# Feed-forward seven-product scheme: fifth product moved to the split low/high bank layout, with the copies, sums and counters around it

A Trainium2 kernel in raw Bass, reviewed for correctness before it was run.

## The reference

~~~python
import math
import jax, jax.numpy as jnp
from jax import lax
import numpy as np
D_MODEL = 1024
BATCH = 1
SEQ = 512
DEPTH = 2
N_MEM = 256
NORM_EPS = 1e-6
ROPE_THETA = 500000.0
HEAD_DIM = 64
ROT_DIM = HEAD_DIM // 4
BLOCK = 128
LRU_WIDTH = D_MODEL
LRU_HEADS = 4
LRU_HEAD_DIM = LRU_WIDTH // LRU_HEADS
CONV_WIDTH = 4
LRU_C = 8.0
B_HEADS = 8
B_WIDTH = B_HEADS * HEAD_DIM
DILATED_PATTERN = ((128, 1), (512, 4), (2048, 16))
C_HEADS = 16
C_KV_HEADS = 2
C_WINDOW = 128
C_Q_WIDTH = C_HEADS * HEAD_DIM
C_KV_WIDTH = C_KV_HEADS * HEAD_DIM
C_QKV = C_Q_WIDTH + 2 * C_KV_WIDTH
XA_HEADS = 4
XA_HEAD_DIM = 128
XA_WIDTH = XA_HEADS * XA_HEAD_DIM
D_FF = -(-8 * D_MODEL // (3 * 256)) * 256
AB_IN = 2 * LRU_WIDTH + 3 * B_WIDTH
AB_SPLITS = (LRU_WIDTH, 2 * LRU_WIDTH, 2 * LRU_WIDTH + B_WIDTH, 2 * LRU_WIDTH + 2 * B_WIDTH)
AB_OUT = LRU_WIDTH + B_WIDTH
N_EVEN = (DEPTH + 1) // 2
N_ODD = DEPTH // 2
NEG = -1e30
kernel_name = "hybrid_rglru_dilated_swa_sink_block"
def rms_norm(x, g):
    xf = x.astype(jnp.float32)
    xf = xf * lax.rsqrt(jnp.mean(xf * xf, axis=-1, keepdims=True) + NORM_EPS)
    return (xf * g.astype(jnp.float32)).astype(x.dtype)
def rope_tables(L):
    inv = ROPE_THETA ** (-jnp.arange(0, ROT_DIM, 2, dtype=jnp.float32) / ROT_DIM)
    ang = jnp.arange(L, dtype=jnp.float32)[:, None] * inv[None, :]
    return jnp.cos(ang), jnp.sin(ang)
def partial_rope(x, cos, sin):
    half = ROT_DIM // 2
    cos = cos.astype(x.dtype)
    sin = sin.astype(x.dtype)
    x1 = x[..., :half]
    x2 = x[..., half:ROT_DIM]
    return jnp.concatenate([x1 * cos - x2 * sin, x2 * cos + x1 * sin, x[..., ROT_DIM:]], axis=-1)
def banded_attention(q, k, v, max_dist, sinks=None):
    Bsz, Hq, L, hd = q.shape
    Hkv = k.shape[1]
    G = Hq // Hkv
    nb = -(-L // BLOCK)
    Lp = nb * BLOCK
    pad = ((0, 0), (0, 0), (0, Lp - L), (0, 0))
    qb = jnp.pad(q, pad).reshape(Bsz, Hkv, G, nb, BLOCK, hd)
    kb = jnp.pad(k, pad).reshape(Bsz, Hkv, nb, BLOCK, hd)
    vb = jnp.pad(v, pad).reshape(Bsz, Hkv, nb, BLOCK, hd)
    def band(t):
        prev = jnp.pad(t, ((0, 0), (0, 0), (1, 0), (0, 0), (0, 0)))[:, :, :nb]
        return jnp.concatenate([prev, t], axis=3)
    kband, vband = band(kb), band(vb)
    s = jnp.einsum('bhgnqd,bhnkd->bhgnqk', qb, kband).astype(jnp.float32) * (hd ** -0.5)
    blk = jnp.arange(nb)[:, None, None]
    qpos = blk * BLOCK + jnp.arange(BLOCK)[None, :, None]
    kpos = (blk - 1) * BLOCK + jnp.arange(2 * BLOCK)[None, None, :]
    dist = qpos - kpos
    mask = (dist >= 0) & (dist <= max_dist) & (kpos >= 0)
    s = jnp.where(mask, s, NEG)
    m = jnp.max(s, axis=-1, keepdims=True)
    if sinks is not None:
        sk = sinks.astype(jnp.float32).reshape(1, Hkv, G, 1, 1, 1)
        m = jnp.maximum(m, sk)
        e = jnp.exp(s - m)
        den = jnp.sum(e, axis=-1, keepdims=True) + jnp.exp(sk - m)
    else:
        e = jnp.exp(s - m)
        den = jnp.sum(e, axis=-1, keepdims=True)
    p = e / den
    lse = (m + jnp.log(den))[..., 0]
    o = jnp.einsum('bhgnqk,bhnkd->bhgnqd', p.astype(v.dtype), vband)
    o = o.reshape(Bsz, Hq, Lp, hd)[:, :, :L]
    lse = lse.reshape(Bsz, Hq, Lp)[:, :, :L]
    return o, lse
def dilated_attention(q, k, v):
    Bsz, H, L, hd = q.shape
    outs, lses = [], []
    for window, d in DILATED_PATTERN:
        Ld = L // d
        def to_strided(t):
            return t.reshape(Bsz, H, Ld, d, hd).transpose(0, 1, 3, 2, 4).reshape(Bsz, H * d, Ld, hd)
        o, lse = banded_attention(to_strided(q), to_strided(k), to_strided(v), window // d)
        outs.append(o.reshape(Bsz, H, d, Ld, hd).transpose(0, 1, 3, 2, 4).reshape(Bsz, H, L, hd))
        lses.append(lse.reshape(Bsz, H, d, Ld).transpose(0, 1, 3, 2).reshape(Bsz, H, L))
    w = jax.nn.softmax(jnp.stack(lses, axis=0), axis=0)
    o = jnp.sum(w[..., None] * jnp.stack(outs, axis=0).astype(jnp.float32), axis=0)
    return o.astype(q.dtype)
def causal_depthwise_conv(x, w, b):
    L = x.shape[1]
    xp = jnp.pad(x, ((0, 0), (CONV_WIDTH - 1, 0), (0, 0)))
    y = b + xp[:, 0:L] * w[0]
    for tap in range(1, CONV_WIDTH):
        y = y + xp[:, tap:tap + L] * w[tap]
    return y
def block_diag_linear(x, w, b):
    Bsz, L, _ = x.shape
    xh = x.reshape(Bsz, L, LRU_HEADS, LRU_HEAD_DIM)
    y = jnp.einsum('blhi,hij->blhj', xh, w) + b
    return y.reshape(Bsz, L, LRU_WIDTH)
def rg_lru(x, wa, ba, wx, bx, lam):
    r = jax.nn.sigmoid(block_diag_linear(x, wa, ba).astype(jnp.float32))
    i = jax.nn.sigmoid(block_diag_linear(x, wx, bx).astype(jnp.float32))
    log_a = -LRU_C * r * jax.nn.softplus(-lam.astype(jnp.float32))
    a = jnp.exp(log_a)
    u = jnp.sqrt(-jnp.expm1(2.0 * log_a)) * (i * x.astype(jnp.float32))
    def combine(left, right):
        a1, b1 = left
        a2, b2 = right
        return a1 * a2, a2 * b1 + b2
    _, h = lax.associative_scan(combine, (a, u), axis=1)
    return h.astype(x.dtype)
def lru_dilated_mixer(h, cos, sin, w_in, conv_w, conv_b, wa, ba, wx, bx, lam, w_out):
    Bsz, L, _ = h.shape
    proj = h @ w_in
    x_br, y_br, q, k, v = jnp.split(proj, list(AB_SPLITS), axis=-1)
    rec = rg_lru(causal_depthwise_conv(x_br, conv_w, conv_b), wa, ba, wx, bx, lam) * jax.nn.gelu(y_br)
    def heads(t):
        return t.reshape(Bsz, L, B_HEADS, HEAD_DIM).transpose(0, 2, 1, 3)
    q = partial_rope(heads(q), cos, sin)
    k = partial_rope(heads(k), cos, sin)
    att = dilated_attention(q, k, heads(v)).transpose(0, 2, 1, 3).reshape(Bsz, L, B_WIDTH)
    return jnp.concatenate([rec, att], axis=-1) @ w_out
def swa_sink_mixer(h, cos, sin, w_qkv, b_qkv, sinks, w_out, b_out):
    Bsz, L, _ = h.shape
    proj = h @ w_qkv + b_qkv
    q, k, v = jnp.split(proj, [C_Q_WIDTH, C_Q_WIDTH + C_KV_WIDTH], axis=-1)
    q = partial_rope(q.reshape(Bsz, L, C_HEADS, HEAD_DIM).transpose(0, 2, 1, 3), cos, sin)
    k = partial_rope(k.reshape(Bsz, L, C_KV_HEADS, HEAD_DIM).transpose(0, 2, 1, 3), cos, sin)
    v = v.reshape(Bsz, L, C_KV_HEADS, HEAD_DIM).transpose(0, 2, 1, 3)
    o, _ = banded_attention(q, k, v, C_WINDOW - 1, sinks)
    return o.transpose(0, 2, 1, 3).reshape(Bsz, L, C_Q_WIDTH) @ w_out + b_out
def memory_cross_attention(h, mem_n, wq, wkv, wo):
    Bsz, L, _ = h.shape
    M = mem_n.shape[1]
    q = (h @ wq).reshape(Bsz, L, XA_HEADS, XA_HEAD_DIM)
    k, v = jnp.split(mem_n @ wkv, 2, axis=-1)
    k = k.reshape(Bsz, M, XA_HEADS, XA_HEAD_DIM)
    v = v.reshape(Bsz, M, XA_HEADS, XA_HEAD_DIM)
    s = jnp.einsum('blhd,bmhd->bhlm', q, k).astype(jnp.float32) * (XA_HEAD_DIM ** -0.5)
    p = jax.nn.softmax(s, axis=-1)
    o = jnp.einsum('bhlm,bmhd->blhd', p.astype(v.dtype), v).reshape(Bsz, L, XA_WIDTH)
    return o @ wo
def swiglu(h, w_gate_up, w_down):
    gate, up = jnp.split(h @ w_gate_up, 2, axis=-1)
    return (jax.nn.silu(gate) * up) @ w_down
def setup_inputs(seed: int = 0) -> dict:
    key = jax.random.key(seed)
    ks = jax.random.split(key, 32)
    f32 = jnp.float32
    def nrm(k, shape, fan_in):
        return jax.random.normal(k, shape, f32) * (fan_in ** -0.5)
    def gain(k, shape):
        return 1.0 + 0.02 * jax.random.normal(k, shape, f32)
    def small(k, shape):
        return 0.01 * jax.random.normal(k, shape, f32)
    a_c = jax.random.uniform(ks[8], (N_EVEN, LRU_WIDTH), f32, 0.9, 0.999)
    a0 = a_c ** (1.0 / LRU_C)
    lru_lambda = jnp.log(a0) - jnp.log1p(-a0)
    return {
        "x": jax.random.normal(ks[0], (BATCH, SEQ, D_MODEL), f32),
        "mem": jax.random.normal(ks[1], (BATCH, N_MEM, D_MODEL), f32),
        "mix_norm": gain(ks[2], (DEPTH, D_MODEL)),
        "ab_w_in": nrm(ks[3], (N_EVEN, D_MODEL, AB_IN), D_MODEL),
        "lru_conv_w": nrm(ks[4], (N_EVEN, CONV_WIDTH, LRU_WIDTH), CONV_WIDTH),
        "lru_conv_b": small(ks[5], (N_EVEN, LRU_WIDTH)),
        "lru_wa": nrm(ks[6], (N_EVEN, LRU_HEADS, LRU_HEAD_DIM, LRU_HEAD_DIM), LRU_HEAD_DIM),
        "lru_ba": small(ks[7], (N_EVEN, LRU_HEADS, LRU_HEAD_DIM)),
        "lru_wx": nrm(ks[9], (N_EVEN, LRU_HEADS, LRU_HEAD_DIM, LRU_HEAD_DIM), LRU_HEAD_DIM),
        "lru_bx": small(ks[10], (N_EVEN, LRU_HEADS, LRU_HEAD_DIM)),
        "lru_lambda": lru_lambda,
        "ab_w_out": nrm(ks[11], (N_EVEN, AB_OUT, D_MODEL), AB_OUT),
        "c_w_qkv": nrm(ks[12], (N_ODD, D_MODEL, C_QKV), D_MODEL),
        "c_b_qkv": small(ks[13], (N_ODD, C_QKV)),
        "c_sinks": 0.5 * jax.random.normal(ks[14], (N_ODD, C_HEADS), f32),
        "c_w_out": nrm(ks[15], (N_ODD, C_Q_WIDTH, D_MODEL), C_Q_WIDTH),
        "c_b_out": small(ks[16], (N_ODD, D_MODEL)),
        "xa_norm": gain(ks[17], (DEPTH, D_MODEL)),
        "xa_mem_norm": gain(ks[18], (DEPTH, D_MODEL)),
        "xa_wq": nrm(ks[19], (DEPTH, D_MODEL, XA_WIDTH), D_MODEL),
        "xa_wkv": nrm(ks[20], (DEPTH, D_MODEL, 2 * XA_WIDTH), D_MODEL),
        "xa_wo": nrm(ks[21], (DEPTH, XA_WIDTH, D_MODEL), XA_WIDTH),
        "ffn_norm": gain(ks[22], (DEPTH, D_MODEL)),
        "ffn_w_gate_up": nrm(ks[23], (DEPTH, D_MODEL, 2 * D_FF), D_MODEL),
        "ffn_w_down": nrm(ks[24], (DEPTH, D_FF, D_MODEL), D_FF),
        "final_norm": gain(ks[25], (D_MODEL,)),
    }
def reference(x, mem, mix_norm, ab_w_in, lru_conv_w, lru_conv_b, lru_wa, lru_ba, lru_wx, lru_bx,
              lru_lambda, ab_w_out, c_w_qkv, c_b_qkv, c_sinks, c_w_out, c_b_out, xa_norm,
              xa_mem_norm, xa_wq, xa_wkv, xa_wo, ffn_norm, ffn_w_gate_up, ffn_w_down, final_norm):
    cos, sin = rope_tables(x.shape[1])
    h = x
    for layer in range(DEPTH):
        j = layer // 2
        hn = rms_norm(h, mix_norm[layer])
        if layer % 2 == 0:
            h = h + lru_dilated_mixer(hn, cos, sin, ab_w_in[j], lru_conv_w[j], lru_conv_b[j],
                                      lru_wa[j], lru_ba[j], lru_wx[j], lru_bx[j], lru_lambda[j],
                                      ab_w_out[j])
        else:
            h = h + swa_sink_mixer(hn, cos, sin, c_w_qkv[j], c_b_qkv[j], c_sinks[j],
                                   c_w_out[j], c_b_out[j])
        h = h + memory_cross_attention(rms_norm(h, xa_norm[layer]), rms_norm(mem, xa_mem_norm[layer]),
                                       xa_wq[layer], xa_wkv[layer], xa_wo[layer])
        h = h + swiglu(rms_norm(h, ffn_norm[layer]), ffn_w_gate_up[layer], ffn_w_down[layer])
    return rms_norm(h, final_norm)
_drawn_inputs = setup_inputs
def setup_inputs(seed=0):
    import zlib
    import numpy as np
    out = dict(_drawn_inputs(seed))
    spreads = {}
    factors = {'mix_norm': 4.425,
     'lru_ba': 8.0,
     'lru_bx': 8.0,
     'c_b_qkv': 6.196,
     'c_sinks': 24.403,
     'c_b_out': 18.15,
     'xa_norm': 8.0,
     'xa_mem_norm': 8.0,
     'ffn_norm': 2.81,
     'final_norm': 7.865}
    for name, (base, spread) in spreads.items():
        noise = np.random.default_rng([zlib.crc32(name.encode()), seed]).standard_normal(out[name].shape)
        drawn = base * np.exp(spread * noise) if base else spread * noise
        out[name] = __import__('jax').numpy.asarray(drawn.astype(out[name].dtype))
    for name, factor in factors.items():
        out[name] = (out[name] * factor).astype(out[name].dtype)
    return out
~~~

## The kernel before

This version passed the check below.

Parts that the change does not touch are left out, as marked.

~~~python
import concourse.bass as bass
from concourse import mybir
from contextlib import ExitStack
F32 = mybir.dt.float32
F32R = mybir.dt.float32r
ALU = mybir.AluOpType
ACT = mybir.ActivationFunctionType
AX = mybir.AxisListType
P = 128
T = 512
D = 1024
DB = D // P
TB = T // P
M = 256
MB = M // P
LRU_HEADS = 4
B_HEADS = 8
C_HEADS = 16
HD = 64
XH = 4
D_FF = 2816
EPS = 1e-6
LRU_C = 8.0
CONV = 4
NEG = -1e30
BANK = 512
SLOTS = 4
CHUNK = (12, 10)
PLAIN = 3
QUADS = (CHUNK[0] - 2 * PLAIN, CHUNK[1])
PAIRS0 = {(0, 0): PLAIN, (0, 1): CHUNK[0] // 2, (1, 0): 11 + PLAIN, (1, 1): 11 + CHUNK[0] // 2}
QUAD0 = {(0, 0): 0, (0, 1): QUADS[0], (1, 0): sum(QUADS), (1, 1): sum(QUADS) + QUADS[0]}
QHALF = T // 2
Z_SLOT = {1: 0, 2: 2, 3: 7, 4: 3, 5: 4, 6: 5, 7: 6}
Z_HIGHS = (1, 2, 4, 5, 6, 7, 3)
APART = (1, 2, 3, 4, 6, 7)
Z_STEP = {slot: 2 if slot in [Z_SLOT[i] for i in APART] else 1 for slot in range(8)}
Z_UNIT = {slot: 4 * sum(Z_STEP[before] for before in range(slot)) for slot in range(8)}
Z_HIGH_UNIT = {i: 4 * sum(Z_STEP.values()) + 4 * j for j, i in enumerate(i for i in Z_SLOT if i not in APART)}
Z_LOWS = (1, 5, 2, 6, 3, 7, 4)
KIND_SLOT = {1: 0, 5: 1, 2: 2, 6: 3, 3: 4, 7: 5, 4: 6}
STAGES = [("in_x", 2, 4), ("in_q", 1, 4), ("gates", 4, 1), ("in_k", 1, 4),
          ("in_v", 1, 4), ("mixer", 2, 6), ("out0", 2, 6)]
for _l in (0, 1):
    if _l:
        STAGES += [("qkv_q0", 1, 4), ("qkv_kv", 1, 2), ("window", 2, 4), ("out1", 2, 4)]
    STAGES += [(f"xq{_l}", 1, 4), (f"xattn{_l}", 2, 2), (f"xo{_l}", 2, 2),
               (f"up{_l}0", PLAIN, 4), (f"quads{_l}0", QUADS[0], 0), (f"down{_l}0", 2, CHUNK[0] // 2),
# ... lines 49 to 55 left out
UNITS = _u
# ... lines 57 to 62 left out
LAST_BY_TOKEN = 3
OUT0_ROWS = (4, 0, 1, 2, 3, 5)
STEPS, Y_UNITS = 12, 8
PAIRS, Q_UNITS = C_HEADS // 2, 4
PACKS = ((0, 1, 2, 8), (3, 4, 5), (6, 7))
PACK0 = 64
SPREAD1 = (PACK0 + 176, PACK0 + 48, 32)
ROT = HD // 4
NORMS = ("mix0", "xa0", "ffn0", "mix1", "xa1", "ffn1")
NORM = {n: i for i, n in enumerate(NORMS)}
SPLIT = {n: i for i, n in enumerate(("ffn0", "mix1", "ffn1"))}
COL = {}
# ... lines 75 to 80 left out
NCOL = _c
FIRST_TURN = {1: 2, 3: 3, 5: 4}
WARM = 9
FIRST_UNITS = 6
QUARTERS = 4
def split_turns(second, end):
    if end - second == 2:
        return {-1: end, 2: end + 1, 3: end + 2, 5: end + 3, 7: end + 4, DB: end + 6}
    return {-1: second + 3, 0: min(second + 4, end + 2), 1: min(second + 5, end + 2), 2: min(second + 6, end + 2),
            3: end + 2, 5: end + 3, 7: end + 4, DB: end + 6}
def counts(lead, window, last=None):
    table, value = {}, 0
    for l in (0, 1):
        for c in (0, 1):
            order = [(0, i) for i in lead]
            for n in range(QUADS[c]):
                in_order = last if last and n + 1 == QUADS[c] else window
                order += [(n + later, i) for later, i in in_order if n + later < QUADS[c] and (n + later, i) not in order]
            for n, i in order:
                value += 1
                table[QUAD0[l, c] + n, i] = value
    return table
DONE = counts((1,), ((0, 5), (0, 6), (0, 2), (0, 3), (0, 7), (1, 1), (0, 4)), ((0, 5), (0, 6), (0, 2), (0, 7), (0, 3), (0, 4)))
SUMMED = counts((1, 2, 4, 3), ((1, 1), (1, 2), (1, 4), (1, 3)))
HIGH = counts((1, 5, 2, 6, 3, 7), ((0, 3), (1, 1), (0, 7), (0, 4), (1, 5), (1, 2), (1, 6)))
LOW = counts((1, 5, 2, 6, 3, 7), ((0, 6), (1, 1), (0, 3), (0, 7), (0, 4), (1, 5), (1, 2)))
COPIED = counts(("zero", "c1"), ((0, "c5"), (0, "u2"), (0, "u2d"), (0, "u3"), (1, "zero"), (1, "c1")))
def xattn_plan():
    return dict(scores=[(i, 0, M, M * i) for i in range(TB)], reduces=[(0, TB, M)], probs=[(M * i, M) for i in range(TB)],
                turns=[(M * i + P * j, BANK * j + P * i) for j in range(MB) for i in range(TB)],
                t_width=MB * BANK, values=[(j, BANK * j, 0, T, j == 0) for j in range(MB)], width=TB * M)
def window_plan():
    chunks = ((0, 1), (2, 3))
    first = [max(i - 1, 0) for i in range(TB)]
    wide = [P * (i - first[i] + 1) for i in range(TB)]
    start = [sum(wide[:i]) for i in range(TB)]
    blocks = [[(i, j, start[i] + P * (j - first[i])) for i in c for j in range(first[i], i + 1)] for c in chunks]
    return dict(chunks=chunks, first=first, wide=wide, start=start, base=[start[c[0]] for c in chunks], blocks=blocks,
                c_wide=[P * len(b) for b in blocks], width=sum(wide))
# ... lines 120 to 125 left out
def trunk(nc, x, mem, w_in, w_gates, w_out0, w_qkv, w_out1, xa_wq, xa_wkv, xa_wo, w_gate_up, w_down,
          vectors, gains, mask0, mask1, rope_cos, rope_sin, identity, out):
    ctx = ExitStack()
    with ctx:
# ... lines 130 to 181 left out
        mv = at("mv", [P, MB, 512], F32, z_mv)
        gate_i = at("gate_i", [P, 2, T], F32, z_mk)
        lru_d = at("lru_d", [P, 4, T], F32, z_mk)
        y_in = at("y_in", [P, 2, T], F32, z_mv)
        zf_hi, zf_lo = f_hi[:, 4:12, :], f_lo[:, 4:12, :]
        zq = at("zq", [P, 60, QHALF], F32, z_zh)
        zq_r = at("zq_r", [P, 60, QHALF], F32R, z_zh)
        quad_raw = at("quad_raw", [P, SLOTS, 4, 2 * P], F32, z_raw)
        quad_raw_lo = at("quad_raw_lo", [P, SLOTS, 4, 2 * P], F32R, z_raw)
        quad_hi = at("quad_hi", [P, 8, 4, P], F32R, z_wh)
        quad_v = at("quad_v", [P, 2, 4, 4, P], F32, z_x)
        quad_v_lo = at("quad_v_lo", [P, 2, 4, 4, P], F32R, z_x)
        copied = at("copied", [P, 2, QHALF], F32, z_mv)
        apart = at("apart", [P, 2, QHALF], F32, z_mv + 2048)
        gain = at("gain", [P, D], F32, z_y + 8192)
        row_sq = at("row_sq", [P, 2 * TB, BANK], F32, z_zh)
        y_out = at("y_out", [P, TB, D], F32, z_zl)
        sq = at("sq", [P, 2, T], F32, z_const)
        acc = at("acc", [P, T], F32, z_const + 4096)
        rstd = at("rstd", [P, T], F32, z_const + 6144)
        ident = at("ident", [P, P], F32, z_const + 8192)
        ones_r = at("ones_r", [P, P], F32R, z_const + 8704)
        ones = ones_r[:].bitcast(F32)
        vec = at("vec", [P, NCOL], F32, z_const + 9216)
        z_small = z_const + 9216 + (4 * NCOL + 31) // 32 * 32
        small = at("small", [P, 8 * 8], F32, z_small)
# ... lines 208 to 218 left out
        ps = ctx.enter_context(nc.psum_tensor("ps", [P, 8, BANK], F32))
        flat = ps[:, :, :].rearrange("p b n -> p (b n)")
        def bank(group, m):
            return (group % 2) * 4 + m
        def quad_block(q, i, j, lo=False):
            return (quad_raw_lo if lo else quad_raw)[:, 2 * (q % 2) + i - 1, :, P * (j - 1):P * j]
        def kind_full(q, i):
# ... lines 226 to 230 left out
        def kind_lo(q, i):
# ... lines 232 to 235 left out
            return quad_v_lo[:, q % 2, {5: 0, 6: 1, 7: 2, 4: 3}[i]]
        def kind_hi(i):
            return quad_hi[:, KIND_SLOT[i]]
        def home(g, n, i, side=0):
            return ps[:, bank(g + n, i), QHALF * side:QHALF * side + QHALF]
        def bank_pair(g, n, i, side=0):
            return ps[:, bank(g + n, i):bank(g + n, i) + 2, QHALF * side:QHALF * side + QHALF]
        def low_and_high(i, k):
            u = Z_UNIT[Z_SLOT[i]] + 2 * k
            return zq_r[:, u:u + 2, :]
        def z_rows(i):
            step = 2 if i in APART else 1
            lo = Z_UNIT[Z_SLOT[i]]
            hi = lo + 1 if i in APART else Z_HIGH_UNIT[i]
            return slice(lo, lo + 3 * step + 1, step), slice(hi, hi + 3 * step + 1, step)
        def halves(tile):
            return tile.rearrange("p (a n) -> p a n", a=2)
        def runs():
            return [(l, c) for l in (0, 1) for c in (0, 1)]
        AFTER_RUN = {UNIT0[f"down{l}{c}"] + j: (QUAD0[l, c] + QUADS[c], j) for l, c in runs() for j in range(SLOTS)}
# ... lines 256 to 265 left out
        def sem(name):
            return ctx.enter_context(nc.semaphore(name))
# ... lines 268 to 326 left out
        ATTN = {}
# ... lines 328 to 634 left out
        def _(pe):
            def product(o, half, kk, c0, c1, rhi, rlo, start, stop, unit_starts):
                whi, wlo = w_hi[:, half, kk, c0:c1], w_lo[:, half, kk, c0:c1]
                ins = pe.matmul(o, whi, rhi, start=start, stop=False)
# ... lines 639 to 642 left out
            def group(g_static, g, u0_static, u0, units, rhs, done, n=T, before=None, hook=None, first=0, last=None,
                      attention_told=False, only=False, hook_at=None, hooks={}):
                for j in range(first, units if last is None else last):
# ... lines 646 to 648 left out
                    if j == 0:
                        if g_static >= 2:
                            pe.wait_ge(s_free[g_static % 2], 4 * (g_static // 2) + (g - g_static) * 2)
                    pe.wait_ge(s_lo, u0 + j + 1)
                    half = (u0_static + j) % SLOTS
# ... lines 654 to 694 left out
            def stage(name, units, rhs, done, ready=None, norm=None, first=0):
# ... lines 696 to 720 left out
                else:
                    for s in range(rest):
                        group(at_g + s, at_g + s, at_u + units * s, at_u + units * s, units, rhs, done)
            def ahead(name, units, rhs, done, ready, told=True):
                g0, u0 = GROUP0[name], UNIT0[name]
                return lambda j: group(g0, g0, u0, u0, units, rhs, done, before=ready, first=j, last=j + 1,
                                       attention_told=told)
            def norm_sum(norm, g):
                if norm in SPLIT:
                    pe.wait_ge(s_acl, SPLIT[norm] + 1)
                else:
                    pe.wait_ge(s_acc, NORM[norm] + 1)
                pe.wait_ge(s_free[g % 2], free_needed(g))
                if norm[:2] == "xa":
                    for t in range(TB):
# ... lines 736 to 739 left out
                pe.matmul(ps[:, bank(g, 3), :], ones_r[:], acc_hi[:], start=True, stop=False)
                pe.matmul(ps[:, bank(g, 3), :], ones_r[:], acc_lo[:], start=False, stop=True).then_inc(s_sum, 1)
            g_sum = GROUP0["in_x"] + 1
            def token_sums():
# ... lines 744 to 748 left out
            def token_rows():
                pe.wait_ge(s_diag, TB)
                pe.matmul(ps[:, bank(g_sum, 3), :], ones[:], acc[:], start=True, stop=True).then_inc(s_sum, 1)
            def memory_sum(norm, g):
                pe.wait_ge(s_ms, 5)
                pe.wait_ge(s_free[g % 2], free_needed(g))
                pe.matmul(ps[:, bank(g, 2), 0:M], ones[:], mem_rstd[:], start=True, stop=True)
                for t in range(MB):
# ... lines 757 to 763 left out
            def zf(k):
                return zf_hi[:, k, :], zf_lo[:, k, :]
            def quad_high_ready(l, q, i):
                if q == QUAD0[l, 0]:
                    pe.wait_ge(s_zql, 7 * l + Z_LOWS.index(i) + 1)
                pe.wait_ge(s_wh, HIGH[q, i])
            def quad_low_weights(q, i, o):
                pe.wait_ge(s_wl, LOW[q, i])
                lo, hi = z_rows(i)
                for k in range(4):
                    ins = pe.matmul(o, kind_lo(q, i)[:, k, :], zq_r[:, hi, :][:, k, :], start=False, stop=k == 3,
                                    skip_group_check=True)
                ins.then_inc(s_p, 1)
            def quad_product_apart(l, q, i, both, o, start=False):
                quad_high_ready(l, q, i)
                for k in range(4):
                    pe.matmul(both, kind_hi(i)[:, k, :], low_and_high(i, k), start=start and k == 0, stop=False,
                              skip_group_check=True)
                quad_low_weights(q, i, o)
            def quad_product(l, q, i, o):
                quad_high_ready(l, q, i)
                lo, hi = z_rows(i)
                for k in range(4):
                    pe.matmul(o, kind_hi(i)[:, k, :], zq_r[:, hi, :][:, k, :], start=False, stop=False, skip_group_check=True)
                    pe.matmul(o, kind_hi(i)[:, k, :], zq_r[:, lo, :][:, k, :], start=False, stop=False, skip_group_check=True)
                quad_low_weights(q, i, o)
            def quads(l, c):
                g0, n_quads = GROUP0[f"quads{l}{c}"], QUADS[c]
                def first_product(n):
                    pe.wait_ge(s_free[(g0 + n) % 2], free_needed(g0 + n))
                    quad_product_apart(l, QUAD0[l, c] + n, 1, ps[:, bank(g0 + n, 1), :], home(g0, n, 1), True)
                first_product(0)
                for n in range(n_quads):
                    q = QUAD0[l, c] + n
                    b, a, d = home(g0, n, 0), home(g0, n, 1), home(g0, n, 2)
                    b_wide, a_wide, d_wide = (ps[:, bank(g0 + n, i), :] for i in (0, 1, 2))
                    pe.wait_ge(s_cp, COPIED[q, "zero"])
                    quad_product(l, q, 5, d)
                    pe.wait_ge(s_cp, COPIED[q, "c1"])
                    quad_product_apart(l, q, 6, a_wide, a)
                    quad_product_apart(l, q, 2, b_wide, b)
                    if n + 1 < n_quads:
                        pe.wait_ge(s_cp, COPIED[q, "u2d"])
                        quad_product_apart(l, q, 3, d_wide, d)
                        quad_product_apart(l, q, 7, a_wide, a)
                        first_product(n + 1)
                    else:
                        pe.wait_ge(s_cp, COPIED[q, "u2d"])
                        quad_product_apart(l, q, 7, a_wide, a)
                        quad_product_apart(l, q, 3, d_wide, d)
                    pe.wait_ge(s_cp, COPIED[q, "u3"])
                    quad_product_apart(l, q, 4, a_wide, a)
            def z_ready(norm):
                return lambda k: pe.wait_ge(s_zl, NORM[norm] * DB + k + 1)
            def attention(a, l, fill, next_unit):
                g = GROUP0[a["name"]]
                pe.wait_ge(s_free[g % 2], free_needed(g))
                def scores(n):
                    if n == 0:
                        pe.wait_ge(s_xl, 8 * l + 2)
# ... lines 824 to 861 left out
                scores(1)
                pe.wait_ge(s_free[(g + 1) % 2], free_needed(g + 1))
                fill(0)
                scores(2)
# ... lines 866 to 877 left out
                values(3)
            def memory_keys(l, units, halves=(0, 1)):
                a, u0 = (mx, UNIT0["mixer"] + Y_UNITS) if l == 0 else (wn, UNIT0["window"] + Q_UNITS)
                for j in units:
# ... lines 882 to 926 left out
            def values_by_token():
                g, u0 = GROUP0["in_v"], UNIT0["in_v"]
                pe.wait_ge(s_free[g % 2], free_needed(g))
                for j in range(4):
                    pe.wait_ge(s_lo, u0 + j + 1)
# ... lines 932 to 961 left out
            def mixer_turns(p, e, c):
                n = 2 * p + e
                k = 3 * n + c
                if k == 0:
                    pe.wait_ge(s_free[(GROUP0["mixer"] + 1) % 2], free_needed(GROUP0["mixer"] + 1))
                    pe.wait_ge(s_v0, TB)
                if c == 0:
# ... lines 969 to 1226 left out
        def _(dve):
# ... lines 1228 to 1588 left out
            for l in (0, 1):
                if l:
# ... lines 1591 to 1695 left out
                    dve.wait_ge(wn["s_max"], 4 * PAIRS)
                    dve.nop().then_inc(s_free[GROUP0["window"] % 2], 4)
                    window_copied(6, 0)
                    low_to(wn_unit + 9)
# ... lines 1700 to 1712 left out
                    dve.wait_ge(wn["s_o_lo"], PAIRS)
                    dve.nop().then_inc(s_free[(GROUP0["window"] + 1) % 2], 4)
                    residual("xa1", "out1", bias="b_out", group0=GROUP0["out1"],
                             units=(UNIT0["out1"] + 4, UNIT0["xq1"]))
# ... lines 1717 to 1723 left out
                def plain_gate(i):
                    n = PLAIN * l + i
                    for p in range(2):
                        dve.wait_ge(s_ff, 4 * n + p + 1)
                        dve.tensor_tensor(ff_g[:, p, :], ps[:, bank(g0 + i, p), :], rstd[:], ALU.mult).then_inc(s_ff_gate, 1)
                def plain_up(i):
                    n = PLAIN * l + i
                    for p in range(2):
                        dve.wait_ge(s_ff, 4 * n + p + 3)
                        dve.tensor_tensor(ff_u[:, p, :], ps[:, bank(g0 + i, 2 + p), :], rstd[:], ALU.mult).then_inc(s_ff_up, 1)
                    dve.wait_ge(s_ff_gate, 2 * n + 2)
                    dve.wait_ge(s_ff_up, 2 * n + 2)
                    dve.nop().then_inc(s_free[(g0 + i) % 2], 4)
                def plain_product(i):
                    n = PLAIN * l + i
                    for p in range(2):
                        dve.wait_ge(s_ff_silu, 2 * n + p + 1)
                        dve.tensor_tensor(ff_u[:, p, :], ff_g[:, p, :], ff_u[:, p, :], ALU.mult).then_inc(s_ff_prod, 1)
                def plain_low(i):
                    n = PLAIN * l + i
# ... lines 1744 to 1781 left out
                def weight_low(q, i):
                    dve.wait_ge(s_wh, HIGH[q, i])
                    dve.tensor_tensor(kind_lo(q, i), kind_full(q, i), kind_hi(i).bitcast(F32), ALU.subtract).then_inc(s_wl, 1)
                def quad_begin(q):
                    weight_sum(q, 1)
                    weight_low(q, 1)
                    weight_sum(q, 2)
                    weight_sum(q, 4)
                    weight_sum(q, 3)
                    weight_low(q, 5)
                    weight_low(q, 2)
                    weight_low(q, 6)
                    weight_low(q, 3)
                    weight_low(q, 7)
                def quads(c, rest, later):
                    qg, n_quads = GROUP0[f"quads{l}{c}"], QUADS[c]
                    down0 = UNIT0[f"down{l}{c}"]
                    def free(n):
                        dve.wait_ge(s_c, 3 * (QUAD0[l, c] + n) + 3)
                        dve.nop().then_inc(s_free[(qg + n) % 2], 4)
                    def first_tile(n):
                        ff = ff_u if n % 2 else ff_g
                        dve.wait_ge(s_apart, QUAD0[l, c] + n + 1)
                        dve.tensor_tensor(halves(ff[:, 0, :]), bank_pair(qg, n, 0), apart[:], ALU.add).then_inc(s_c, 1)
                    def second_tile(n):
                        q = QUAD0[l, c] + n
                        ff = ff_u if n % 2 else ff_g
                        dve.wait_ge(s_p, DONE[q, 3])
                        dve.wait_ge(s_cp, COPIED[q, "u3"])
                        dve.tensor_tensor(halves(ff[:, 1, :]), bank_pair(qg, n, 2), copied[:], ALU.add).then_inc(s_c, 1)
                    def second_tile_apart(n):
                        ff = ff_u if n % 2 else ff_g
                        dve.wait_ge(s_c, 3 * (QUAD0[l, c] + n) + 1)
                        dve.tensor_tensor(halves(ff[:, 1, :]), halves(ff[:, 1, :]), bank_pair(qg, n, 2, 1),
                                          ALU.add).then_inc(s_c, 1)
                    def gated(n, p):
                        q = QUAD0[l, c] + n
                        dve.wait_ge(s_c, 3 * q + 3 - p)
                        dve.wait_ge(s_q_silu, 2 * (q // 2) + 2 - p)
                        dve.tensor_tensor(ff_u[:, p, :], ff_g[:, p, :], ff_u[:, p, :], ALU.mult).then_inc(s_q_prod, 1)
                    def f_low(n, p):
                        r = (QUAD0[l, c] + n) // 2
                        tile = 2 * (PAIRS0[l, c] - 11 * l - sum(CHUNK[:c]) // 2 + n // 2) + p
                        dve.wait_ge(s_q_hi, 2 * r + (1 if p else 2))
                        dve.tensor_tensor(f_lo[:, tile, :], ff_u[:, p, :], f_hi[:, tile, :].bitcast(F32),
                                          ALU.subtract).then_inc(s_ff_lo, 1)
                    for n in range(n_quads):
                        q, up, more = QUAD0[l, c] + n, n % 2, n + 1 < n_quads
                        if n:
                            weight_low(q, 6)
# ... lines 1832 to 1851 left out
                            weight_low(q, 4)
                            free(n - 1)
                        if more:
                            weight_sum(q + 1, 2)
                            if n:
                                free(n - 1)
                                weight_low(q, 7)
                            weight_sum(q + 1, 4)
                            weight_sum(q + 1, 3)
                            weight_low(q, 4)
                        else:
                            low_to(down0 + 2)
                        if more:
                            weight_low(q + 1, 5)
                            if n and not up:
                                f_low(n - 1, 0)
                        second_tile(n)
                        if more:
                            weight_low(q + 1, 2)
                        second_tile_apart(n)
                        if n == 0:
                            later()
                    gated(n_quads - 1, 1)
                    f_low(n_quads - 1, 1)
                    first_tile(n_quads - 1)
# ... lines 1877 to 1925 left out
            low_to(last_u + 8)
            dve.tensor_scalar(small[:, 8:12], small[:, 0:4], 1.0 / D, EPS, ALU.mult, ALU.add).then_inc(s_mean, 1)
            low_to(last_u + 10)
            for t in range(TB):
# ... lines 1930 to 1935 left out
        def _(act):
            def weight_high(u):
                act.wait_ge(s_raw[u % SLOTS], 32 * (u // SLOTS + 1))
                if u == 0:
                    act.activation(w_hi[:, 0, 1], raw[:, 0, 1], ACT.Copy).then_inc(s_hi, 1)
                else:
                    act.activation(w_hi[:, u % SLOTS], raw[:, u % SLOTS], ACT.Copy).then_inc(s_hi, 1)
            def residual(norm):
                def high(dst, m):
                    act.activation(dst[:, m, :], h[:, m, :], ACT.Identity, scale=v(f"g_{norm}", m)).then_inc(s_zh, 1)
                if norm != "mix0":
                    act.activation(root[:], v("eps"), ACT.Sqrt)
# ... lines 1948 to 1970 left out
                if norm in SPLIT:
                    act.wait_ge(s_acc, NORM[norm] + 1)
                    act.activation(acc_hi[:], acc[:], ACT.Copy).then_inc(s_ach, 1)
                if norm == "mix0":
                    act.wait_ge(s_tok_sum, 1)
                    act.activation(rms_tok[:, 0:TB], ps[:, bank(GROUP0["in_x"] + 1, 2), 0:TB], ACT.Sqrt, bias=v("eps"),
                                   scale=1.0 / D).then_inc(s_tok_rms, 1)
                    weight_high(FIRST_UNITS - 1)
                    act.wait_ge(s_sum, NORM[norm] + 1)
                    act.activation(rstd[:], ps[:, bank(GROUP0["in_x"] + 1, 3), :], ACT.Copy).then_inc(s_rms, 1)
                    return
                act.wait_ge(s_sum, NORM[norm] + 1)
                if norm[:2] == "xa":
                    act.activation(rms_q[:, TB:], ps[:, rms_bank[norm], 0:TB], ACT.Sqrt, bias=v("eps"),
                                   scale=1.0 / D).then_inc(s_rms, 1)
                    return
                act.activation(sq[:, 0, :], ps[:, rms_bank[norm], :], ACT.Sqrt, bias=v("eps"),
                               scale=1.0 / D).then_inc(s_rms, 1)
            rms_bank = {"mix1": bank(GROUP0["qkv_q0"] + 1, 3)}
            for l in (0, 1):
# ... lines 1991 to 1997 left out
            def memory_root():
                act.wait_ge(s_ms, 6)
                b = bank(GROUP0["gates"], 2)
                act.activation(mem_rstd[:], ps[:, b, 0:M], ACT.Sqrt, bias=v("eps"), scale=1.0 / D).then_inc(s_ms, 1)
                act.activation(small[:, 2:4], ps[:, b + 1, 0:MB], ACT.Sqrt, bias=v("eps"), scale=1.0 / D).then_inc(s_ms, 1)
            def memory_high(l, tiles=range(DB)):
                act.wait_ge(s_mem, 16 * (l + 1))
                for m in tiles:
                    act.activation(mem_hi[l][:, m, :], (mem_x0, mem_x1)[l][:, m, :], ACT.Identity,
                                   scale=v(f"g_mem{l}", m)).then_inc(s_mh, 1)
            def output(a, tile, k):
                act.wait_ge(a["s_head"], a["before"] + tile + 1)
                act.activation(f_hi[:, k, :], ps[:, a["o_banks"][tile % 2], :], ACT.Copy).then_inc(a["s_o_hi"], 1)
            def attention(a, l):
                def exps(n):
# ... lines 2013 to 2023 left out
                def turned(n):
# ... lines 2025 to 2027 left out
                    for half in range(2):
                        t0 = (a["bank"](4) + half) * BANK
                        act.activation(a["prob_th"][n % 3][:, BANK * half:BANK * (half + 1)], flat[:, t0:t0 + BANK],
                                       ACT.Copy).then_inc(s_pth, 1)
                def values_high(t):
                    act.wait_ge(a["s_filler"], MB * l + t + 1)
# ... lines 2034 to 2136 left out
            def mixer_copied(p, e, c):
# ... lines 2138 to 2144 left out
                act.activation(mx["prob_t"][n][:, c0:c0 + w], ps[:, mx["t_banks"][(3 * n + c) % 2], 0:w],
                               ACT.Copy).then_inc(mx["s_pt_act"], 1)
            for s in range(STEPS + 5):
                if output_of(s) is not None:
# ... lines 2149 to 2162 left out
            for l in (0, 1):
                if l:
# ... lines 2165 to 2194 left out
                    def window_copied(p, e):
# ... lines 2196 to 2200 left out
                        act.activation(wn["prob_t"][n][:, c0:c0 + w], ps[:, wn["t_banks"][1], 0:w],
                                       ACT.Copy).then_inc(wn["s_pt_act"], 1)
                    def q_biased(t):
                        n = t + 1 if t < 4 else t + 3
# ... lines 2205 to 2218 left out
                    act.activation(v1[:, :, :].rearrange("p a n -> p (a n)"), ps[:, wn["t_banks"][0], :],
                                   ACT.Copy).then_inc(s_v1, 1)
                    q_biased(4)
                    q_biased(5)
# ... lines 2223 to 2269 left out
                def plain_silu(i):
                    n = PLAIN * l + i
                    for p in range(2):
                        act.wait_ge(s_ff_gate, 2 * n + p + 1)
                        act.activation(ff_g[:, p, :], ff_g[:, p, :], ACT.Silu).then_inc(s_ff_silu, 1)
                def plain_high(i):
                    n = PLAIN * l + i
                    for p in range(2):
                        act.wait_ge(s_ff_prod, 2 * n + p + 1)
                        act.activation(f_hi[:, 2 * i + p, :], ff_u[:, p, :], ACT.Copy).then_inc(s_ff_hi, 1)
                def z_high(i):
                    if i in (1, 2, 4):
# ... lines 2282 to 2284 left out
                    lo, hi = z_rows(i)
                    act.activation(zq_r[:, hi, :], zq[:, lo, :], ACT.Copy).then_inc(s_zqh, 1)
                def weight_high(c, n, i):
                    q = QUAD0[l, c] + n
                    if n:
                        act.wait_ge(s_p, DONE[q - 1, i])
                    else:
                        slot_left(act, l, c, KIND_SLOT[i] // 2)
                    if i in (1, 2, 3):
                        slot = 2 * (q % 2) + (0 if i == 1 else 1)
                        act.wait_ge(s_qraw[slot], 32 * (q // 2 + 1))
                    else:
                        act.wait_ge(s_v, SUMMED[q, {5: 1, 6: 2, 7: 3, 4: 4}[i]])
                    act.activation(kind_hi(i), kind_full(q, i), ACT.Copy).then_inc(s_wh, 1)
                def quads(c, rest, later):
                    qg, n_quads = GROUP0[f"quads{l}{c}"], QUADS[c]
                    def copy_first(n):
                        act.wait_ge(s_free[(qg + n) % 2], free_needed(qg + n))
                        act.activation(home(qg, n, 2), cos_t[:, 0:QHALF], ACT.Copy, scale=0.0).then_inc(s_cp, 1)
                        act.wait_ge(s_p, DONE[QUAD0[l, c] + n, 1])
                        act.activation(ps[:, bank(qg + n, 0), :], ps[:, bank(qg + n, 1), :], ACT.Copy).then_inc(s_cp, 1)
                    def copy_apart(n):
                        q = QUAD0[l, c] + n
                        act.wait_ge(s_p, DONE[q, 4])
                        if q:
                            act.wait_ge(s_c, 3 * q)
                        act.activation(apart[:], bank_pair(qg, n, 0, 1), ACT.Copy).then_inc(s_apart, 1)
                    def copy_fifth(n):
                        q = QUAD0[l, c] + n
                        act.wait_ge(s_p, DONE[q, 5])
                        if q:
                            act.wait_ge(s_c, 3 * q - 2)
                        act.activation(copied[:, 1, :], home(qg, n, 2), ACT.Copy).then_inc(s_cp, 1)
                    def copy_second_sum(n):
                        act.wait_ge(s_p, DONE[QUAD0[l, c] + n, 6])
                        act.activation(copied[:, 0, :], home(qg, n, 1), ACT.Copy).then_inc(s_cp, 1)
                        act.activation(home(qg, n, 2, 1), home(qg, n, 1, 1), ACT.Copy).then_inc(s_cp, 1)
                    def copy_third_sum(n):
                        act.wait_ge(s_p, DONE[QUAD0[l, c] + n, 7])
                        act.activation(ps[:, bank(qg + n, 3), :], ps[:, bank(qg + n, 1), :], ACT.Copy).then_inc(s_cp, 1)
                    def f_high(n, p):
                        r = (QUAD0[l, c] + n) // 2
                        tile = 2 * (PAIRS0[l, c] - 11 * l - sum(CHUNK[:c]) // 2 + n // 2) + p
                        act.wait_ge(s_q_prod, 2 * r + (1 if p else 2))
                        act.activation(f_hi[:, tile, :], ff_u[:, p, :], ACT.Copy).then_inc(s_q_hi, 1)
                    def silu(n, p):
                        q = QUAD0[l, c] + n
                        act.wait_ge(s_c, 3 * q if p == 0 else 3 * q + 2)
                        act.activation(ff_g[:, p, :], ff_g[:, p, :], ACT.Silu).then_inc(s_q_silu, 1)
                    copy_first(0)
                    for n in range(n_quads):
                        up, more = n % 2, n + 1 < n_quads
                        if n:
                            copy_apart(n - 1)
                            if up:
                                silu(n - 1, 1)
                            else:
                                f_high(n - 1, 1)
                        elif more:
                            weight_high(c, 1, 1)
                        copy_fifth(n)
                        if n == 0:
                            rest()
                        if n:
                            weight_high(c, n, 7)
                        weight_high(c, n, 4)
                        copy_second_sum(n)
                        if more:
                            weight_high(c, n + 1, 5)
                            weight_high(c, n + 1, 2)
                        if up:
                            silu(n, 0)
                        elif n:
                            f_high(n - 1, 0)
                        if n == 0:
                            later()
                        if more:
                            weight_high(c, n + 1, 6)
                        copy_third_sum(n)
                        if more:
# ... lines 2365 to 2396 left out
            for t in range(TB):
                row_squares(1, t)
                act.wait_ge(s_sq, len(NORMS) * DB + TB + t + 1)
                act.activation(small[:, 12 + t:13 + t], small[:, TB + t:TB + t + 1], ACT.Sqrt, bias=small[:, 8 + t:9 + t],
                               scale=1.0 / D).then_inc(s_rms, 1)
                act.wait_ge(s_gained, t + 1)
                act.wait_ge(s_rstd, len(NORMS) + t + 1)
                act.activation(y_out[:, t, 0:BANK], y_out[:, t, 0:BANK], ACT.Copy,
                               scale=small[:, 16 + t:17 + t]).then_inc(s_fin_o[0], 1)
            act.wait_ge(s_fin_o[0], TB)
            act.dma_start(out[(TB - 1) * P:TB * P, 0:BANK], y_out[:, TB - 1, 0:BANK]).then_inc(s_out, 16)
def tables():
# ... lines 2409 to 2420 left out
    mask1 = np.tile(pair, (1, TB)).astype(np.float32)
# ... lines 2422 to 2425 left out
    cos16, sin16 = np.tile(cos, (P // (rot // 2), 1)), np.tile(np.concatenate([-sin, sin]), (P // rot, 1))
# ... lines 2427 to 2429 left out
def kernel(**inputs):
# ... lines 2431 to 2436 left out
    side = np.concatenate([np.arange(ROT, HD), np.arange(ROT), np.arange(HD, P)])
    def side_by_side(w, c0, c1):
        w = np.array(w)
        w[..., c0:c1] = w[..., c0:c1].reshape(*w.shape[:-1], -1, P)[..., side].reshape(*w.shape[:-1], c1 - c0)
# ... lines 2441 to 2454 left out
    args = {k: nc.dram_tensor(f"in_{k}", w.shape, mybir.dt.from_np(w.dtype), kind="ExternalInput").ap()
            for k, w in arrays.items()}
    out = nc.dram_tensor("out", (T, D), F32, kind="ExternalOutput").ap()
# ... lines 2458 to 2461 left out
~~~

## The change

The fifth of the seven block products now uses the same layout as the other six. One wide matmul per k-block puts the low part in one half of a PSUM bank and the high part in the other, opened with `start=True`. The scalar engine therefore no longer zeroes the bank or seeds its second half. It copies both halves of the fifth product and of the second sum into a larger `copied` buffer, and the vector engine adds the halves in a new step, `copied_halves`. `apart` moves onto the idle `sq` space, the `s_c` and `COPIED` counts are renumbered, and the scalar engine's `rest()` runs after the second-sum copy so that the tensor engine waits less.

~~~diff
--- before.py
+++ after.py
@@ -32,9 +32,9 @@
 QUAD0 = {(0, 0): 0, (0, 1): QUADS[0], (1, 0): sum(QUADS), (1, 1): sum(QUADS) + QUADS[0]}
 QHALF = T // 2
 Z_SLOT = {1: 0, 2: 2, 3: 7, 4: 3, 5: 4, 6: 5, 7: 6}
 Z_HIGHS = (1, 2, 4, 5, 6, 7, 3)
-APART = (1, 2, 3, 4, 6, 7)
+APART = (1, 2, 3, 4, 5, 6, 7)
 Z_STEP = {slot: 2 if slot in [Z_SLOT[i] for i in APART] else 1 for slot in range(8)}
 Z_UNIT = {slot: 4 * sum(Z_STEP[before] for before in range(slot)) for slot in range(8)}
 Z_HIGH_UNIT = {i: 4 * sum(Z_STEP.values()) + 4 * j for j, i in enumerate(i for i in Z_SLOT if i not in APART)}
 Z_LOWS = (1, 5, 2, 6, 3, 7, 4)
@@ -103,9 +103,9 @@
 DONE = counts((1,), ((0, 5), (0, 6), (0, 2), (0, 3), (0, 7), (1, 1), (0, 4)), ((0, 5), (0, 6), (0, 2), (0, 7), (0, 3), (0, 4)))
 SUMMED = counts((1, 2, 4, 3), ((1, 1), (1, 2), (1, 4), (1, 3)))
 HIGH = counts((1, 5, 2, 6, 3, 7), ((0, 3), (1, 1), (0, 7), (0, 4), (1, 5), (1, 2), (1, 6)))
 LOW = counts((1, 5, 2, 6, 3, 7), ((0, 6), (1, 1), (0, 3), (0, 7), (0, 4), (1, 5), (1, 2)))
-COPIED = counts(("zero", "c1"), ((0, "c5"), (0, "u2"), (0, "u2d"), (0, "u3"), (1, "zero"), (1, "c1")))
+COPIED = counts(("c1",), ((0, "c5"), (0, "u2"), (0, "u3"), (1, "c1")))
 def xattn_plan():
     return dict(scores=[(i, 0, M, M * i) for i in range(TB)], reduces=[(0, TB, M)], probs=[(M * i, M) for i in range(TB)],
                 turns=[(M * i + P * j, BANK * j + P * i) for j in range(MB) for i in range(TB)],
                 t_width=MB * BANK, values=[(j, BANK * j, 0, T, j == 0) for j in range(MB)], width=TB * M)
@@ -190,10 +190,10 @@
         quad_raw_lo = at("quad_raw_lo", [P, SLOTS, 4, 2 * P], F32R, z_raw)
         quad_hi = at("quad_hi", [P, 8, 4, P], F32R, z_wh)
         quad_v = at("quad_v", [P, 2, 4, 4, P], F32, z_x)
         quad_v_lo = at("quad_v_lo", [P, 2, 4, 4, P], F32R, z_x)
-        copied = at("copied", [P, 2, QHALF], F32, z_mv)
-        apart = at("apart", [P, 2, QHALF], F32, z_mv + 2048)
+        copied = at("copied", [P, 2, 2, QHALF], F32, z_mv)
+        apart = at("apart", [P, 2, QHALF], F32, z_const)
         gain = at("gain", [P, D], F32, z_y + 8192)
         row_sq = at("row_sq", [P, 2 * TB, BANK], F32, z_zh)
         y_out = at("y_out", [P, TB, D], F32, z_zl)
         sq = at("sq", [P, 2, T], F32, z_const)
@@ -779,15 +779,8 @@
                 for k in range(4):
                     pe.matmul(both, kind_hi(i)[:, k, :], low_and_high(i, k), start=start and k == 0, stop=False,
                               skip_group_check=True)
                 quad_low_weights(q, i, o)
-            def quad_product(l, q, i, o):
-                quad_high_ready(l, q, i)
-                lo, hi = z_rows(i)
-                for k in range(4):
-                    pe.matmul(o, kind_hi(i)[:, k, :], zq_r[:, hi, :][:, k, :], start=False, stop=False, skip_group_check=True)
-                    pe.matmul(o, kind_hi(i)[:, k, :], zq_r[:, lo, :][:, k, :], start=False, stop=False, skip_group_check=True)
-                quad_low_weights(q, i, o)
             def quads(l, c):
                 g0, n_quads = GROUP0[f"quads{l}{c}"], QUADS[c]
                 def first_product(n):
                     pe.wait_ge(s_free[(g0 + n) % 2], free_needed(g0 + n))
@@ -796,20 +789,19 @@
                 for n in range(n_quads):
                     q = QUAD0[l, c] + n
                     b, a, d = home(g0, n, 0), home(g0, n, 1), home(g0, n, 2)
                     b_wide, a_wide, d_wide = (ps[:, bank(g0 + n, i), :] for i in (0, 1, 2))
-                    pe.wait_ge(s_cp, COPIED[q, "zero"])
-                    quad_product(l, q, 5, d)
+                    quad_product_apart(l, q, 5, d_wide, d, True)
                     pe.wait_ge(s_cp, COPIED[q, "c1"])
                     quad_product_apart(l, q, 6, a_wide, a)
                     quad_product_apart(l, q, 2, b_wide, b)
                     if n + 1 < n_quads:
-                        pe.wait_ge(s_cp, COPIED[q, "u2d"])
+                        pe.wait_ge(s_cp, COPIED[q, "u2"])
                         quad_product_apart(l, q, 3, d_wide, d)
                         quad_product_apart(l, q, 7, a_wide, a)
                         first_product(n + 1)
                     else:
-                        pe.wait_ge(s_cp, COPIED[q, "u2d"])
+                        pe.wait_ge(s_cp, COPIED[q, "u2"])
                         quad_product_apart(l, q, 7, a_wide, a)
                         quad_product_apart(l, q, 3, d_wide, d)
                     pe.wait_ge(s_cp, COPIED[q, "u3"])
                     quad_product_apart(l, q, 4, a_wide, a)
@@ -1796,28 +1788,33 @@
                 def quads(c, rest, later):
                     qg, n_quads = GROUP0[f"quads{l}{c}"], QUADS[c]
                     down0 = UNIT0[f"down{l}{c}"]
                     def free(n):
-                        dve.wait_ge(s_c, 3 * (QUAD0[l, c] + n) + 3)
+                        dve.wait_ge(s_c, 4 * (QUAD0[l, c] + n) + 4)
                         dve.nop().then_inc(s_free[(qg + n) % 2], 4)
                     def first_tile(n):
                         ff = ff_u if n % 2 else ff_g
                         dve.wait_ge(s_apart, QUAD0[l, c] + n + 1)
                         dve.tensor_tensor(halves(ff[:, 0, :]), bank_pair(qg, n, 0), apart[:], ALU.add).then_inc(s_c, 1)
+                    def copied_halves(n):
+                        dve.wait_ge(s_cp, COPIED[QUAD0[l, c] + n, "u2"])
+                        ff = ff_u if n % 2 else ff_g
+                        dve.tensor_tensor(halves(ff[:, 1, :]), copied[:, 0, :, :], copied[:, 1, :, :], ALU.add).then_inc(s_c, 1)
                     def second_tile(n):
                         q = QUAD0[l, c] + n
                         ff = ff_u if n % 2 else ff_g
                         dve.wait_ge(s_p, DONE[q, 3])
                         dve.wait_ge(s_cp, COPIED[q, "u3"])
-                        dve.tensor_tensor(halves(ff[:, 1, :]), bank_pair(qg, n, 2), copied[:], ALU.add).then_inc(s_c, 1)
+                        dve.wait_ge(s_c, 4 * q + 1)
+                        dve.tensor_tensor(halves(ff[:, 1, :]), halves(ff[:, 1, :]), bank_pair(qg, n, 2), ALU.add).then_inc(s_c, 1)
                     def second_tile_apart(n):
                         ff = ff_u if n % 2 else ff_g
-                        dve.wait_ge(s_c, 3 * (QUAD0[l, c] + n) + 1)
+                        dve.wait_ge(s_c, 4 * (QUAD0[l, c] + n) + 2)
                         dve.tensor_tensor(halves(ff[:, 1, :]), halves(ff[:, 1, :]), bank_pair(qg, n, 2, 1),
                                           ALU.add).then_inc(s_c, 1)
                     def gated(n, p):
                         q = QUAD0[l, c] + n
-                        dve.wait_ge(s_c, 3 * q + 3 - p)
+                        dve.wait_ge(s_c, 4 * q + 4 - p)
                         dve.wait_ge(s_q_silu, 2 * (q // 2) + 2 - p)
                         dve.tensor_tensor(ff_u[:, p, :], ff_g[:, p, :], ff_u[:, p, :], ALU.mult).then_inc(s_q_prod, 1)
                     def f_low(n, p):
                         r = (QUAD0[l, c] + n) // 2
@@ -1860,8 +1857,9 @@
                             weight_sum(q + 1, 3)
                             weight_low(q, 4)
                         else:
                             low_to(down0 + 2)
+                        copied_halves(n)
                         if more:
                             weight_low(q + 1, 5)
                             if n and not up:
                                 f_low(n - 1, 0)
@@ -2298,28 +2296,25 @@
                     act.activation(kind_hi(i), kind_full(q, i), ACT.Copy).then_inc(s_wh, 1)
                 def quads(c, rest, later):
                     qg, n_quads = GROUP0[f"quads{l}{c}"], QUADS[c]
                     def copy_first(n):
-                        act.wait_ge(s_free[(qg + n) % 2], free_needed(qg + n))
-                        act.activation(home(qg, n, 2), cos_t[:, 0:QHALF], ACT.Copy, scale=0.0).then_inc(s_cp, 1)
                         act.wait_ge(s_p, DONE[QUAD0[l, c] + n, 1])
                         act.activation(ps[:, bank(qg + n, 0), :], ps[:, bank(qg + n, 1), :], ACT.Copy).then_inc(s_cp, 1)
                     def copy_apart(n):
                         q = QUAD0[l, c] + n
                         act.wait_ge(s_p, DONE[q, 4])
                         if q:
-                            act.wait_ge(s_c, 3 * q)
+                            act.wait_ge(s_c, 4 * q)
                         act.activation(apart[:], bank_pair(qg, n, 0, 1), ACT.Copy).then_inc(s_apart, 1)
                     def copy_fifth(n):
                         q = QUAD0[l, c] + n
                         act.wait_ge(s_p, DONE[q, 5])
                         if q:
-                            act.wait_ge(s_c, 3 * q - 2)
-                        act.activation(copied[:, 1, :], home(qg, n, 2), ACT.Copy).then_inc(s_cp, 1)
+                            act.wait_ge(s_c, 4 * q - 3)
+                        act.activation(copied[:, :, 1, :], halves(ps[:, bank(qg + n, 2), :]), ACT.Copy).then_inc(s_cp, 1)
                     def copy_second_sum(n):
                         act.wait_ge(s_p, DONE[QUAD0[l, c] + n, 6])
-                        act.activation(copied[:, 0, :], home(qg, n, 1), ACT.Copy).then_inc(s_cp, 1)
-                        act.activation(home(qg, n, 2, 1), home(qg, n, 1, 1), ACT.Copy).then_inc(s_cp, 1)
+                        act.activation(copied[:, :, 0, :], halves(ps[:, bank(qg + n, 1), :]), ACT.Copy).then_inc(s_cp, 1)
                     def copy_third_sum(n):
                         act.wait_ge(s_p, DONE[QUAD0[l, c] + n, 7])
                         act.activation(ps[:, bank(qg + n, 3), :], ps[:, bank(qg + n, 1), :], ACT.Copy).then_inc(s_cp, 1)
                     def f_high(n, p):
@@ -2328,9 +2323,9 @@
                         act.wait_ge(s_q_prod, 2 * r + (1 if p else 2))
                         act.activation(f_hi[:, tile, :], ff_u[:, p, :], ACT.Copy).then_inc(s_q_hi, 1)
                     def silu(n, p):
                         q = QUAD0[l, c] + n
-                        act.wait_ge(s_c, 3 * q if p == 0 else 3 * q + 2)
+                        act.wait_ge(s_c, 4 * q if p == 0 else 4 * q + 3)
                         act.activation(ff_g[:, p, :], ff_g[:, p, :], ACT.Silu).then_inc(s_q_silu, 1)
                     copy_first(0)
                     for n in range(n_quads):
                         up, more = n % 2, n + 1 < n_quads
@@ -2342,14 +2337,14 @@
                                 f_high(n - 1, 1)
                         elif more:
                             weight_high(c, 1, 1)
                         copy_fifth(n)
-                        if n == 0:
-                            rest()
                         if n:
                             weight_high(c, n, 7)
                         weight_high(c, n, 4)
                         copy_second_sum(n)
+                        if n == 0:
+                            rest()
                         if more:
                             weight_high(c, n + 1, 5)
                             weight_high(c, n + 1, 2)
                         if up:
~~~

## The check

The check is the build for the chip, then a run in the instruction-level simulator with its race detector on. The run must end, and the outputs must be finite and agree with the reference within bounds. The ways it can end:

A. it passes
B. a data race: two accesses to the same memory (SBUF, PSUM or DRAM) that nothing orders, a PSUM bank conflict among them
C. a semaphore race: a wait that different increments can meet, or an increment or clear that is not ordered with a wait and can change what the wait sees
D. deadlock or hang: instructions wait on each other for ever, whether the build finds the cycle, the simulator stops, or the run times out
E. NaN or inf turns up in an output or on the way
F. wrong values: finite, but they differ from the reference by more than the check allows
G. a read of memory that was never written or still holds another tile's data, or an access out of bounds
H. the build refuses the kernel: no space, an operand or instruction that the hardware rules do not allow, or a check of the builder such as low-precision accumulation
I. the chip stops the program with an error

## The review, before the run

**Algebra.** Bank 1 holds u2 = p1+p6, then u3 after product 7, and finally takes p4. Bank 2 holds p5+p3, and bank 3 holds u3. `copied[:, side, 1, :]` is p5 and `copied[:, side, 0, :]` is u2. `copied_halves` adds the two sides and gives [u2, p5]. `second_tile` and `second_tile_apart` then add both sides of banks 2 and 3, giving [u2+p5+p3, u3+p5]. Dropping the "u2d" seed is right, because u2's high side now travels through `copied`.

**PSUM.**
- `quad_product_apart(l, q, 5, d_wide, d, True)` opens all 512 columns of bank 2, so the narrow low-weight matmuls and product 3 accumulate on set bits.
- Bank 2 is free by then: `first_product(n)` waited on `s_free`, and `free` now needs `4*q+4`.
- `copy_first` lost its own `s_free` wait. It still follows `DONE[q, 1]`, which comes after the tensor engine's wait.
- The `copy_fifth` read of bank 2 precedes product 3, because the tensor engine waits for "u2", counted after "c5".
- The u2 read of bank 1 precedes product 7 in both branches. Meanwhile product 2 writes bank 0, a different bank.
- Each `tensor_tensor` has at most one PSUM input.

**s_cp.** There are now four increments per quad: c1, c5, u2, u3. The visible order is `copy_fifth`, `copy_second_sum`, `copy_third_sum`. The next `copy_first` falls in left-out lines, at the place where the old table put zero and c1.

**s_c.** There are four increments per quad:
- `copied_halves` gives 4q+1, `second_tile` 4q+2, `second_tile_apart` 4q+3 and `first_tile` 4q+4.
- `copy_fifth` waits 4q-3, the previous `copied_halves`, which is the only reader of `copied`.
- `copy_apart` waits 4q, the previous `first_tile`.
- `silu` waits 4q or 4q+3, and `gated` waits 4q+4-p.
- Both in-place adds wait for their predecessor. A stale `s_c` count could survive only in a left-out line.

**Z layout.** Slot 1 keeps step 1 and the other seven slots take 2, so the total is 4*15 = 60 units, the size of `zq`. Product 5 uses units 28–35, and product 3's slot ends at unit 59. `Z_HIGH_UNIT` becomes empty, and `z_rows` no longer reads it. Blocks 6, 7 and 3 shift by four units, so the left-out sum code must go through the same tables.

**Space.** `copied` fills the 4096 bytes that `copied` and `apart` shared before. `apart` takes the 2048 bytes of `sq[:, 0, :]`. The last use of `sq` is the vector engine's read of the norm's square root for `rstd`, and `plain_gate` and `plain_silu` put that ahead of `copy_apart(0)`. The next norm writes `sq` after the down product, which consumes the tile that came from the last `apart` read.

**Early write of ff.** `copied_halves` writes `ff[:, 1, :]` earlier than `second_tile` did. For even n the reader of the old data is `gated(n-1, 1)`, and `f_high(n-1, 1)`, which needs it, precedes u2 on the scalar engine. For odd n above 1, the earlier `f_low` has already waited on `f_high`. At n = 0 any plain product that reads `ff_g` must already have come before `second_tile(0)`, and the only hook on that side is the earlier `rest()`.

**Least trust: moving `rest()` on the scalar engine.** `copy_second_sum(0)` waits for product 6, so `rest()` must hold nothing that product 6 needs. If it held `z_high(6)`, the two would wait for ever. The first weights of kind 6 are converted before the loop: `HIGH` and `LOW` both list 6 in their lead. `plain_high(2)` writes f tiles 4 and 5, which `zf` occupies until the last plain group ends. That makes the tail of the third plain group the likely content of `rest()` and `later()`, and product 6 does not use it. In steady state `copied_halves(n)` needs u2, whose vector-side inputs (`weight_low(q, 5)` and `weight_low(q, 6)` among them) all come earlier.

Chances: A 68%, B 9%, C 2%, D 11%, E 1%, F 5%, G 2%, H 2%, I 0%.

Forecast: A

## The result

The version passed the check. It also gave the right result on a Trainium2 chip.

## Which parts matter

Each of these was run through the same check:

- the change without its part at lines 1811 to 1864 (from `dve.tensor_tensor(halves(ff[:, 1, :]), bank_pair(qg, n, 2), copied[:],`) of the kernel before: was refused by the build ("AssertionError: tensor_tensor free size mismatch: AP[0] has 512 elements per partition, AP[2] has 1024 elements per partition /   line 1218, in trunk: @block.vector /   line 1908, in _: quads(0, rest_of_plain, lambda: plain_low(2))")
- the change without its part at lines 2302 to 2321 (from `act.wait_ge(s_free[(qg + n) % 2], free_needed(qg + n))`) of the kernel before: was refused by the build ("AssertionError: activation free size mismatch: AP[0] has 512 elements per partition, AP[1] has 256 elements per partition /   line 1933, in trunk: @block.scalar /   line 2379, in _: quads(0, lambda: plain_silu(2), lambda: plain_high(2))")

## Why

The change keeps one counter rhythm and one bank discipline, and most of the places it moved have an ordering line in the printed code; the others are named below.

**Bank 2 (fifth product).** `quad_product_apart(l, q, 5, d_wide, d, True)` opens all 512 columns, so the scalar engine's zeroing write is no longer needed. By the Trainium skill's page "PSUM — Partial Sum Buffer", an opening matmul clears the bits of the whole bank and then overwrites. The narrow low-weight matmuls and product 3 then add. Without the final `True`, the product would have added to whatever the bank's previous user left (not run). The vector engine returns the bank set only after `dve.wait_ge(s_c, 4 * (QUAD0[l, c] + n) + 4)`.

**Bank reads between products.** `copy_fifth` reads bank 2 and `copy_second_sum` reads bank 1. Product 3 on bank 2 and product 7 on bank 1 come only after `pe.wait_ge(s_cp, COPIED[q, "u2"])`. "u2" is counted after "c5", so that one wait covers both reads. While bank 1 is read, product 2 writes bank 0.

**`s_cp`.** The table now holds c1, c5, u2, u3 for each quad, and the four copies give one increment each. Leaving "zero" in the table would have made the waits expect an increment that nobody gives (not run).

**`s_c`.** Each quad gives four increments: `copied_halves`, `second_tile`, `second_tile_apart`, `first_tile`. The buffer `copied` is written again after `4 * q - 3`, which is the previous `copied_halves`. The buffer `apart` is written again after `4 * q`, which is the previous `first_tile`. The in-place adds wait for `4 * q + 1` and `+ 2`. One unrenumbered `3 * q` would have asked for fewer increments than the step it guards against needs (not run).

**`zq`.** Seven slots of two units and slot 1 of one give 4 × 15 = 60 units, the declared size.

**`rest()`.** The tool text of the left-out-part runs names the first-chunk hooks. On the scalar engine they are `lambda: plain_silu(2), lambda: plain_high(2)`. On the vector engine they are `rest_of_plain, lambda: plain_low(2)`.

In the scalar code `copy_second_sum(0)` now stands before `plain_silu(2)` and waits for product 6. The matching low weights of the lead-in are made in `quad_begin`, which includes `weight_low(q, 6)`. The earlier scalar work at n = 0 waits for products 1 and 5, for loads, for lead-in sums, for `slot_left`, whose body is left out, and, after the first quad, for an earlier `copied_halves`. None of the printed waits needs the silu, and the run ended, so no cycle closed.

**`ff_g` at n = 0.** "u2" is now signalled before `plain_silu(2)`, so the scalar side no longer puts the silu ahead of the first write of `ff_g[:, 1, :]`. What remains is on the vector side: `plain_product` waits on `s_ff_silu` and reads `ff_g`, and the wait that orders this read ahead of `copied_halves(0)` is in the left-out lines. Between `copied_halves(n)` and `second_tile(n)` the printed code calls no hook, and `later()` comes after both. `rest()` must therefore stand in the left-out lines above.

**The two left-out-part runs.** Both stopped at the build on sizes: 512 against 1024 elements, and 512 against 256. They show that the wide `copied` buffer ties the scalar and vector parts together. They say nothing about ordering, because neither reached the simulator.

**Not settled.** No run isolates the move of `rest()`, of `apart` onto `sq`, or the `start=True`. The position of `rest()` in the vector loop, the second chunk's hooks and the users of `sq` outside the printed lines are known only through the pass. Whether the change saves time is not shown.

## On a chip

The run on a Trainium2 chip gave the right result, so nothing about the values is left open for that run. In general a simulator pass does not fix the starting state of PSUM. The Trainium skill's PSUM page says data and written-bits persist from earlier kernels; here the opening `start=True` matmul is what makes product 5 independent of whatever the bank's previous user left.

## The review in hindsight

The forecast was right. The deciding step was on the place of least trust: "`rest()` must hold nothing that product 6 needs", followed by the check that kind 6 stands in the lead of `HIGH` and `LOW`. The review took the tail of the third plain group as the likely content. The tool text later confirmed it, with `plain_silu(2)` and `plain_high(2)` on the scalar engine.

The counts of `s_c`, the 60 units of `zq` and the bank reads before "u2" were worked with numbers and held.

One argument was looser than it needed to be. For n = 0 the review says that any plain product that reads `ff_g` "must already have come before `second_tile(0)`", and it points to the earlier `rest()`. The first write of `ff_g[:, 1, :]` is now `copied_halves(0)`, which is earlier. Moving `rest()` also took away the scalar-side order that had put the silu ahead of "u2". The printed lines between the two calls hold no hook, so the conclusion stands, but the tighter bound was the one to state.

## What to carry to other kernels

When a step is added to a counted chain, renumber every wait from a list of the increments per trip, and check each reuse of a buffer against its last reader's number. When a block of work moves past a wait on one engine, list what that wait needs and check that the moved block supplies none of it; then look for orderings that the old position gave for free. A bank that was zeroed by another engine may be opened with the first matmul of its group instead. Check that this matmul covers all the partitions that later ones add to, that clearing the written-bits of the whole bank hits no other open group or seeded data there, and that the bank's earlier readers are ordered before it.
